# A change to a kernel

A Trainium2 kernel in raw Bass. Each change is traced through the code before it is run; then its result is given, and at the end why.

## The inputs

From the reference program:

~~~python
D_MODEL = 1024
BATCH = 1
SEQ = 512
DEPTH = 2
CHUNK = 64
Q_BLOCK = 128
N_HEADS = 4
HEAD_DIM = 128
BRANCH_W = N_HEADS * HEAD_DIM
RET_DK = HEAD_DIM
RET_DV = HEAD_DIM
GLA_DK = HEAD_DIM // 2
GLA_DV = HEAD_DIM
GLA_LOWRANK = 16
GLA_TAU = 16.0
FOX_D = HEAD_DIM
N_BRANCH = 3
D_FF = 2816
CONV_W = 3
ROPE_BASE = 10000.0
EPS = 1e-6
IN_SPLITS = (
    N_HEADS * RET_DK, N_HEADS * RET_DK, N_HEADS * RET_DV, N_HEADS * RET_DV,
    N_HEADS * GLA_DK, N_HEADS * GLA_DK, N_HEADS * GLA_DV, GLA_LOWRANK, N_HEADS * GLA_DV,
    N_HEADS * FOX_D, N_HEADS * FOX_D, N_HEADS * FOX_D, N_HEADS,
)
IN_W = sum(IN_SPLITS)
F32 = jnp.float32
N_MIXERS = 2
POOL_WINDOWS = (2, 4, 8, 16)
N_POOL_GROUPS = len(POOL_WINDOWS)
POOL_GROUP_DIM = D_MODEL // N_POOL_GROUPS
HEAD_DIM_2 = 64
N_HEADS_2 = D_MODEL // HEAD_DIM_2
D_ATTN = N_HEADS_2 * HEAD_DIM_2
ATTN_PATTERNS = ((128, 1), (512, 4), (2048, 16))
N_ATTN_GROUPS = len(ATTN_PATTERNS)
ROPE_THETA = 10000.0
NEG_INF = -1e30
def setup_inputs(seed=0):
    out = dict(first_inputs(seed))
    for name, value in second_inputs(seed + 1).items():
        if name != "x":
            out[name + "_2"] = value
    return out
def setup_inputs(seed=0):
    import zlib
    import numpy as np
    out = dict(_drawn_inputs(seed))
    spreads = {}
    factors = {'norm1_g': 4.917,
     'norm2_g': 5.738,
     'b_gla_a': 6.53,
     'b_fox_f': 6.911,
     'ret_norm_g': 8.0,
     'gla_norm_g': 8.0,
     'q_norm_g': 8.0,
     'k_norm_g': 8.0,
     'b_mg': 8.0,
     'b_conv': 8.0,
     'norm_mix_2': 8.0,
     'norm_ffn_2': 8.0,
     'pool_scale_2': 8.0,
     'attn_w_qkv_2': 3.392,
     'attn_w_out_2': 3.322}
    for name, (base, spread) in spreads.items():
        noise = np.random.default_rng([zlib.crc32(name.encode()), seed]).standard_normal(out[name].shape)
        drawn = base * np.exp(spread * noise) if base else spread * noise
        out[name] = jnp.asarray(drawn.astype(out[name].dtype))
    for name, factor in factors.items():
        out[name] = (out[name] * factor).astype(out[name].dtype)
    return out
~~~

## The kernel

This version passes the check below. Parts that the changes do not touch are left out, as marked.

~~~python
from contextlib import ExitStack
from itertools import chain
import concourse.bass as bass
import numpy as np
from concourse import mybir
F32 = mybir.dt.float32
F32R = mybir.dt.float32r
ALU = mybir.AluOpType
ACT = mybir.ActivationFunctionType
AXX = mybir.AxisListType.X
S = 512
D = 1024
# ... lines 13 to 104 left out
    def up(self, *keys):
        self.n += self.step
        for key in keys:
            key = key if isinstance(key, tuple) else (key,)
            if self.sure:
                assert self.table[key] == self.n, (self.sem, key)
            else:
                assert key not in self.table, key
            self.table[key] = self.n
        return self.sem, self.step
    def at(self, *key):
        if self.sure:
            return self.sem, self.table[key]
        return self.sem, 1
# ... lines 119 to 123 left out
    def wait_ge(self, *waits):
        for w in waits:
            if w is None:
                continue
            sem, value = w
            if self.met.get(id(sem), 0) < value:
                self.met[id(sem)] = value
                self.e.wait_ge(sem, value)
# ... lines 132 to 136 left out
class Marks:
    def __init__(self, sem):
        self.const = Mark(sem("const_set"))
        self.dense = Mark(sem("dense_product"))
        self.attn = Mark(sem("attention_product"))
# ... lines 142 to 146 left out
        self.aattn = Mark(sem("act_attention"))
        self.anorm = Mark(sem("act_norm"))
        self.vtake = Mark(sem("dve_evicted"))
        self.vattn = Mark(sem("dve_attention"))
# ... lines 151 to 170 left out
        self.I, self.T, self.out, self.m, self.raw, self.t, self.bank = I, T, out, marks, raw, t, bank
# ... lines 172 to 186 left out
        self.e, self.q, self.K, self.m, self.t, self.bank, self.I = e, Waits(e), K, K.m, K.t, K.bank, K.I
# ... lines 188 to 232 left out
    P.half_left = False
    for l in range(DEPTH):
        P.layer_begins(l)
        P.order = BIG4
# ... lines 237 to 240 left out
        P.order = ["b0", "b1"]
        weave(P.ret_attention(l), beside(P.fox_inputs(l), ada, 16))
        P.order = BIG3
# ... lines 244 to 250 left out
        P.order = BIG4
# ... lines 252 to 264 left out
        P.order = BIG3
    P.order = BIG4
# ... lines 267 to 277 left out
    P.order = BIG4
# ... lines 279 to 287 left out
class TensorSteps(Steps):
    def __init__(self, e, K):
        super().__init__(e, K)
        self.free = {b: None for b in K.bank}
# ... lines 292 to 327 left out
        self.free[b] = freed()
# ... lines 329 to 383 left out
    def head_rows(self, parts, ready, keys):
        e, q, ident = self.e, self.q, self.t["ident"]
        q.wait_ge(*ready, *[self.free[b] for b, _, _ in parts])
        for j in range(4):
            for b, r, row in parts:
                c = 32 * r + j
                r = slice(32 * r, 32 * r + 32)
                mm = e.matmul(self.bank[b][:, j * 128:j * 128 + 128], bc(ident[r, c:c + 1], 128), row[r, :], start=True,
                              stop=True)
        mm.then_inc(*self.m.stat.up(*keys))
    def spread(self, cols, b, ready, key, n=4):
        e, q = self.e, self.q
        q.wait_ge(ready, self.free[b])
        for r in range(n):
            mm = e.transpose(self.bank[b][:, r * 128:r * 128 + 128], bc(cols[:, r:r + 1], 128), self.t["ident"][:, :])
        mm.then_inc(*self.m.stat.up(key))
    def sums(self, nid, hf):
# ... lines 401 to 403 left out
        q.wait_ge(m.vnorm.at("ss", nid, 6, part_of(nid, 6, hf)), m.anorm.at("sq", nid, 7, part_of(nid, 7, hf)),
# ... lines 405 to 410 left out
        self.free[b] = m.anorm.at("sd", nid, hf)
# ... lines 412 to 422 left out
    def startup(self):
        e, q, m, t = self.e, self.q, self.m, self.t
        q.wait_ge(m.const.at("eps"))
        for j, n in ((4, 56), (0, 117), (1, 66), (2, 117), (3, 66)):
            b = ("s0", "s1")[j % 2]
            q.wait_ge(self.free[b], *[p.at(0) for p in m.par], m.con.at(0))
            e.transpose(self.bank[b][:, 0:n], t["PST"][0:n, j, :], t["ident"][0:n, 0:n]).then_inc(*m.stat.up(("par", j)))
# ... lines 430 to 435 left out
    def ada_row(self, i, b, gs=range(4)):
        e, q, m, t = self.e, self.q, self.m, self.t
        out = self.bank[b]
        q.wait_ge(m.anorm.at("ca"), self.free[b])
# ... lines 440 to 459 left out
        self.free[b] = m.vnorm.at("mod", 0, i)
    def first_sums(self):
        e, q, m, t = self.e, self.q, self.m, self.t
        st = self.bank["t1"]
        q.wait_ge(m.vnorm.at("ss", 0, 6, "w"), m.anorm.at("sq", 0, 7, "w"), self.free["t1"])
# ... lines 465 to 469 left out
        self.free["t1"] = m.anorm.at("sd", 0, 1)
# ... lines 471 to 519 left out
        self.free[b] = m.vnorm.at("mod", l, q_)
    def turn_x(self, ks):
        e, q, m, t = self.e, self.q, self.m, self.t
        for k in ks:
# ... lines 524 to 526 left out
            for r in range(4):
                mm = e.transpose(self.bank[b][:, r * 128:r * 128 + 128], t["XS"][:, r, k * 128:k * 128 + 128],
                                 t["ident"][:, :])
            mm.then_inc(*m.stat.up(("x", k)))
            self.free[b] = (m.vnorm if k % 2 else m.anorm).at("x", k)
# ... lines 532 to 545 left out
        e, q, m, t, bank, free = self.e, self.q, self.m, self.t, self.bank, self.free
# ... lines 547 to 581 left out
    def fox_inputs(self, l):
        m, t, bank = self.m, self.t, self.bank
# ... lines 584 to 590 left out
        for i in range(8):
            key = ("fq", l, i) if i < 4 else ("fk", l, i - 4)
# ... lines 593 to 611 left out
    def fox_norm(self, l):
        m, t = self.m, self.t
        for h in range(4):
            if h % 2 == 0:
# ... lines 616 to 621 left out
                for i in (h, 4 + h, 1 + h, 5 + h):
                    self.free[HEAD_BANKS[2 * (i % 2) + i // 4]] = m.vattn.at("fn", l, i)
            yield None
    def fox_attention(self, l):
        e, q, m, t, bank, free = self.e, self.q, self.m, self.t, self.bank, self.free
        steps = [(h, i) for h in range(4) for i in range(4)]
        def bias(h):
            q.wait_ge(m.vtake.at("cum", l), m.room.at("fbr", l), m.vnorm.at("bothR"), free["o"])
            e.matmul(bank["o"][:, :], bc(t["bothR"][64:128, h:h + 1], 128), t["FBR"][64:128, :], start=True,
                     stop=True).then_inc(*m.attn.up(("fc", l, h)))
            free["o"] = m.aattn.at("fc", l, h)
        def score(n):
            h, i = steps[n]
# ... lines 635 to 643 stand in the diff
            h, i = steps[n]
            b = f"t{n % 2}"
            q.wait_ge(m.vattn.at("fp", l, n), free[b])
            for j in range(i + 1):
                mm = e.transpose(bank[b][:, j * 128:j * 128 + 128], t["foxP"][:, n % 3, j * 128:j * 128 + 128],
                                 t["ident"][:, :])
            mm.then_inc(*m.attn.up(("ft", l, n)))
            free[b] = m.aattn.at("ft", l, n)
        def value(h):
            q.wait_ge(m.aattn.at("ft", l, 4 * h + 3), *[m.atake.at("fv", l, c, u) for c in range(2) for u in range(2)],
# ... lines 654 to 682 left out
        e, q, m, t, bank, free = self.e, self.q, self.m, self.t, self.bank, self.free
# ... lines 684 to 695 left out
        e, q, m, t, bank, free = self.e, self.q, self.m, self.t, self.bank, self.free
# ... lines 697 to 893 left out
    def attn_inputs(self):
# ... lines 895 to 899 left out
        def turn_values():
            for p in turned:
                b = self.take_bank(("avr", p))
                q.wait_ge(m.atake.at("avt", p), self.free[b])
                for n in range(4):
                    c = slice(n * 128, n * 128 + 128)
                    mm = e.transpose(self.bank[b][:, c], t["aV"][:, c], t["ident"][:, :])
# ... lines 907 to 943 left out
        e, q, m, t, bank, free = self.e, self.q, self.m, self.t, self.bank, self.free
# ... lines 945 to 954 left out
    def attn_turn(self, s):
        e, q, m, t, bank, free = self.e, self.q, self.m, self.t, self.bank, self.free
# ... lines 957 to 959 left out
        for hh in range(2):
            for j in range(nt):
                c = 128 * (hh * nt + j)
                mm = e.transpose(bank[b][:, c:c + 128], t["aP"][:, s % 3, hh, j * 128:j * 128 + 128], t["ident"][:, :])
        mm.then_inc(*m.attn.up(("at", s)))
        free[b] = m.aattn.at("at", s)
    def attn_value(self, s):
        e, q, m, t, bank, free = self.e, self.q, self.m, self.t, self.bank, self.free
# ... lines 968 to 985 left out
    def attn_order(self):
        e, q, m, t, bank, free = self.e, self.q, self.m, self.t, self.bank, self.free
        V = t["aG"]
        q.wait_ge(m.vattn.at("msum", 0), free["t1"])
        for n in range(4):
            for r in range(4):
                mm = e.matmul(bank["t1"][32 * n:32 * n + 32, r:r + 5:4], t["ident"][:, r:128:4], V[:, n:n + 5:4],
# ... lines 993 to 996 left out
        m, free = self.m, self.free
# ... lines 998 to 1002 left out
    def finish(self):
        e, q, m, t, bank, free = self.e, self.q, self.m, self.t, self.bank, self.free
        def turn(r, u):
# ... lines 1006 to 1008 left out
            for k in range(4 * u, 4 * u + 4):
                q.wait_ge(m.vnorm.at("y", 1) if r >= 2 and k == 7 else m.anorm.at("y", k, part_of(8, k, r // 2)))
                mm = e.transpose(bank[b][:, (k % 4) * 128:(k % 4) * 128 + 128], t["X"][:, k, r * 128:r * 128 + 128],
                                 t["ident"][:, :])
            mm.then_inc(*m.stat.up(("turned", i)))
            free[b] = m.anorm.at("row_out", i) if u else m.vnorm.at("row_out", i)
# ... lines 1015 to 1029 left out
class ScalarSteps(Steps):
# ... lines 1031 to 1034 left out
    def split(self, n):
        e, q, m, t, K = self.e, self.q, self.m, self.t, self.K
        while self.split_to <= n and self.split_to <= max(K.chunks, default=-1):
            c = self.split_to
            self.split_to += 1
            if c in K.chunks and K.chunks[c]["split"]:
                w = K.chunks[c]["width"]
                q.wait_ge(*K.loaded(c))
                e.activation(t["hi"][:, c % NSLOT, 0:w], K.raw[:, c % NSLOT, 0:w], ACT.Copy).then_inc(*m.hi.up(c))
# ... lines 1044 to 1080 left out
    def rstd(self, st, n, width, ready, out, key):
        self.q.wait_ge(ready)
        self.e.activation(out, st[:, 0:n], ACT.Sqrt, bias=self.t["eps"][:, 0:1], scale=1.0 / width).then_inc(*key)
    def square(self, nid, d, part, ready):
# ... lines 1085 to 1087 left out
        if d == 0:
            q.wait_ge(m.stat.at("sum", nid - 1, 1) if nid else None)
            e.activation(t["SS"][:, c], t["X"][:, 0, c], ACT.Square).then_inc(*m.anorm.up(("sq", nid, 0, part)))
# ... lines 1091 to 1093 left out
        e.activation(t["SQ"][:, d % 2, c], t["X"][:, d, c], ACT.Square).then_inc(*m.anorm.up(("sq", nid, d, part)))
# ... lines 1095 to 1099 left out
    def weigh(self, nid, d, part):
        t, c = self.t, cols_of(part)
        if nid == 8 and (d, part) != (7, 1):
            self.e.activation(t["X"][:, d, c], t["X"][:, d, c], ACT.Copy,
                              scale=t["PAR"][:, 544 + d:545 + d]).then_inc(*self.m.anorm.up(("y", d, part)))
    def x_norm(self, nid):
        e, q, m, t = self.e, self.q, self.m, self.t
        B = None if nid >= 4 else t["MOD"][:, nid // 2, 24 * (nid % 2):24 * (nid % 2) + 8]
        for hf in range(2):
            b = ("t1", "s1")[hf]
            c = halves_of(hf)
            self.rstd(self.bank[b], 2, D, m.stat.at("sum", nid, hf), t["RS"][:, 2 * hf:2 * hf + 2],
                      m.anorm.up(("sd", nid, hf)))
            yield None
            for k in range(KD):
                q.wait_ge(m.vnorm.at("nt", nid, hf, k))
                if B is None:
                    e.activation(t["HH"][:, k, c], t["NT"][:, k % 4, :], ACT.Copy).then_inc(*m.anorm.up(("hh", nid, hf, k)))
                else:
                    q.wait_ge(m.vnorm.at("mods", nid // 2, nid % 2))
                    e.activation(t["HH"][:, k, c], t["NT"][:, k % 4, :], ACT.Identity,
                                 bias=B[:, k:k + 1]).then_inc(*m.anorm.up(("hh", nid, hf, k)))
                if hf == 0 and k == 3:
                    yield None
            yield None
    def startup(self):
        e, q, m, t = self.e, self.q, self.m, self.t
        q.wait_ge(m.const.at("eps"))
        e.activation(t["RS"][:, 8:9], t["eps"][:, 0:1], ACT.Silu)
# ... lines 1129 to 1136 stand in the diff
            q.wait_ge(m.vnorm.at("nt", 0, 1, k))
            e.activation(t["HH"][:, k, :], t["NT"][:, 2 * (k % 2):2 * (k % 2) + 2, :].rearrange("p h c -> p (h c)"),
                         ACT.Identity, bias=t["MOD"][:, 0, k:k + 1]).then_inc(*m.anorm.up(("hh", 0, 1, k)))
    def prologue(self):
        m, t = self.m, self.t
        self.e.activation(t["RS"][:, 9:10], t["eps"][:, 0:1], ACT.Sqrt)
        self.turn_x(range(8))
        self.split(1)
        self.rstd(self.bank["t1"], 4, D, m.stat.at("sum", 0, 1), t["RS"][:, 0:4], m.anorm.up(("sd", 0, 0), ("sd", 0, 1)))
# ... lines 1146 to 1156 left out
    def turn_x(self, ks):
        e, q, m, t = self.e, self.q, self.m, self.t
        for k in ks:
            b = ("s0", "s1", "o", "t0")[k % 4]
            if k % 2 == 0:
                q.wait_ge(m.stat.at("x", k))
                e.activation(t["X"][:, k, :], self.bank[b][:, :], ACT.Copy).then_inc(*m.anorm.up(("x", k)))
            self.square(0, k, "w", (m.vnorm if k % 2 else m.anorm).at("x", k))
# ... lines 1165 to 1168 left out
    def rope(self, key, half, scale, tmp, kept, after=None):
# ... lines 1170 to 1172 left out
        for p in range(0, 128, 2 * half):
            for d, s in ((p, p + half), (p + half, p)):
                a = e.activation(tmp[d:d + half, :], out[s:s + half, :], ACT.Copy, scale=scale)
# ... lines 1176 to 1181 left out
    def ret_values(self, l, c):
        e, q, m, t = self.e, self.q, self.m, self.t
        def take(u):
# ... lines 1185 to 1188 left out
            e.activation(N, N, ACT.Copy, scale=-1.0 / 128).then_inc(*m.atake.up(("rvm", l, c, u)))
# ... lines 1190 to 1197 left out
        e, q, m, t, bank = self.e, self.q, self.m, self.t, self.bank
# ... lines 1199 to 1209 left out
    def fox_inputs(self, l):
# ... lines 1211 to 1217 left out
        e.activation(FFT[z, :], FFT[z, :], ACT.Exp, scale=-1.0).then_inc(*m.atake.up(("fexp", l)))
        q.wait_ge(m.atake.at("fexp", l))
        e.activation(FFT[z, :], FFT[z, :], ACT.Ln, bias=t["one"][z, 0:1]).then_inc(*m.atake.up(("fln", l)))
        for i in range(8):
            key = ("fq", l, i) if i < 4 else ("fk", l, i - 4)
# ... lines 1223 to 1228 left out
            if i == 2:
                q.wait_ge(m.vtake.at("scan", l), m.room.at("fbr", l))
                e.activation(t["FBR"][z, :], FFR[z, :], ACT.Copy, scale=-1.0).then_inc(*m.atake.up(("cumh", l)))
        for c in range(2):
            def take(u, c=c):
                key = ("fv", l, c, u)
                q.wait_ge(m.dense.at(*key), m.stat.at("fsum", l, 1))
                e.activation(t["fv"][:, 2 * u:2 * u + 2, c * 256:c * 256 + 256],
                             self.bank[self.K.where.get(key, "b0")][:, :].rearrange("p (t c) -> p t c", t=2),
                             ACT.Copy).then_inc(*m.atake.up(key))
# ... lines 1239 to 1245 left out
    def fox_attention(self, l):
        e, q, m, t, bank = self.e, self.q, self.m, self.t, self.bank
        P, PT = t["foxP"], t["foxT"]
        CB = [t["foxC0"], t["foxC1"]]
        steps = [(h, i) for h in range(4) for i in range(4)]
        def bias(h):
            q.wait_ge(m.attn.at("fc", l, h), m.vattn.at("fm", l, 4 * (h - 2) + 3) if h >= 2 else None)
            e.activation(CB[h % 2][:, :], bank["o"][:, :], ACT.Copy).then_inc(*m.aattn.up(("fc", l, h)))
# ... lines 1254 to 1258 left out
        def turned(n):
# ... lines 1260 to 1262 left out
            q.wait_ge(m.attn.at("ft", l, n), m.attn.at("fo", l, h - 2) if h >= 2 else None)
            e.activation(dst, bank[f"t{n % 2}"][:, 0:128 * (i + 1)].rearrange("p (j c) -> p j c", c=128),
                         ACT.Copy).then_inc(*m.aattn.up(("ft", l, n)))
        def value(h):
            q.wait_ge(m.attn.at("fo", l, h))
            e.activation(t["EfH"][:, h, :], bank["o"][:, :], ACT.Copy).then_inc(*m.aattn.up(("ef", l, h)))
# ... lines 1269 to 1280 left out
    def gla_inputs(self, l):
        e, q, m, t = self.e, self.q, self.m, self.t
        def keep_k(u):
            key = ("gk", l, u)
            q.wait_ge(m.dense.at(*key))
            e.activation(t["gk"][:, 2 * u:2 * u + 2, :],
                         self.bank[self.K.where.get(key, "b0")][:, :].rearrange("p (t c) -> p t c", t=2),
                         ACT.Copy).then_inc(*m.atake.up(key))
        yield from self.project_rows(keep_k)
        for c in range(2):
            def keep_v(u, c=c):
                key = ("gv", l, c, u)
                q.wait_ge(m.dense.at(*key))
                e.activation(t["gv"][:, 2 * u:2 * u + 2, c * 256:c * 256 + 256],
                             self.bank[self.K.where.get(key, "b0")][:, :].rearrange("p (t c) -> p t c", t=2),
                             ACT.Copy).then_inc(*m.atake.up(key))
            yield from self.project_rows(keep_v)
        for c in range(2):
# ... lines 1299 to 1301 left out
            e.activation(t["gq"][:, c, :], self.bank[self.K.where.get(key, "b0")][:, :], ACT.Copy,
                         scale=64 ** -0.5).then_inc(*m.atake.up(key))
    def gla_attention(self, l):
        e, q, m, t, bank = self.e, self.q, self.m, self.t, self.bank
# ... lines 1306 to 1310 left out
        for u in range(2):
            q.wait_ge(m.aattn.at("gabs", l, u))
            e.activation(TA[:, u, :], TA[:, u, :], ACT.Exp, scale=-1.0).then_inc(*m.aattn.up(("gexp", l, u)))
# ... lines 1314 to 1318 left out
        for u in range(2):
            q.wait_ge(m.attn.at("gd", l, u))
            e.activation(ED[:, u, :], bank[f"t{u}"][:, :], ACT.Exp, scale=1.0 / 16).then_inc(*m.aattn.up(("gd", l, u)))
        q.wait_ge(m.attn.at("ga", l))
        e.activation(AD[:, 0:16], bank["s0"][:, 0:16], ACT.Exp, scale=1.0 / 16).then_inc(*m.aattn.up(("ga", l)))
# ... lines 1324 to 1339 left out
    def gated(self, l, which):
# ... lines 1341 to 1343 left out
        for h in range(4):
# ... lines 1345 to 1349 left out
            e.activation(EH[:, h, :], G[:, h, :], ACT.Copy).then_inc(*m.atake.up(("gateh", l, which, h)))
    def mixing(self, l, dp, branches):
# ... lines 1352 to 1366 left out
        for d in (2 * dp, 2 * dp + 1) if n == 1 else ():
            q.wait_ge(m.vtake.at("mixed", l, d, 1))
            e.activation(t["MH"][:, d, :], t["MX"][:, d % 2, :], ACT.Copy).then_inc(*m.atake.up(("mh", l, d)))
# ... lines 1370 to 1403 left out
    def ffn_jobs(self, i, j):
        e, q, m, t = self.e, self.q, self.m, self.t
        f, b = j // 2, j // 2 % 2
        CB, PAR = t["CB"], t["PAR"]
        if j % 2:
            q.wait_ge(m.vtake.at("gateup", i, f))
            e.activation(t["FH"][:, f, :], CB[:, b, :], ACT.Copy).then_inc(*m.atake.up(("fh", i, f)))
# ... lines 1411 to 1414 left out
        if i >= 2:
            e.activation(CB[:, b, :], out[:, :], ACT.Silu).then_inc(*m.atake.up(("silu", i, f)))
# ... lines 1417 to 1419 left out
        e.activation(CB[:, b, :], out[:, :], ACT.Identity, scale=PAR[:, w2:w2 + 1],
                     bias=PAR[:, bias:bias + 1]).then_inc(*m.atake.up(("tap", i, f)))
        q.wait_ge(m.vtake.at("conv", i, f))
        e.activation(CB[:, b, :], CB[:, b, :], ACT.Silu).then_inc(*m.atake.up(("silu", i, f)))
    def ffn_up(self, i):
        yield from self.projects(range(2 * KF), (1, 3, 5, 7)[i], lambda j: self.ffn_jobs(i, j))
    def pool_mixer(self):
        e, q, m, t = self.e, self.q, self.m, self.t
        def high(d):
            q.wait_ge(m.vtake.at("mean", d))
            e.activation(t["PH"][:, d, :], self.bank[POOL_BANKS[d % 2]][:, :], ACT.Copy).then_inc(*m.atake.up(("ph", d)))
        def scaled(d):
            q.wait_ge(m.dense.at("z", d))
            e.activation(t["ZH"][:, d, :], self.bank[self.K.where.get(("z", d), "b0")][:, :], ACT.Copy,
                         scale=t["PAR"][:, 552 + d:553 + d]).then_inc(*m.atake.up(("z", d)))
        def take(j):
# ... lines 1436 to 1440 left out
            e.activation(t["U"][:, d % 2, 16:16 + S], self.bank[self.K.where.get(key, "b0")][:, :],
                         ACT.Copy).then_inc(*m.atake.up(key))
# ... lines 1443 to 1462 left out
    def attn_inputs(self):
# ... lines 1464 to 1470 left out
        def keep_rows(u):
            key = ("av", 0, u)
            q.wait_ge(m.dense.at(*key))
            e.activation(t["av"][:, 2 * u:2 * u + 2, 0:256],
                         self.bank[self.K.where.get(key, "b0")][:, :].rearrange("p (t c) -> p t c", t=2),
                         ACT.Copy).then_inc(*m.atake.up(key))
        def keep_tile(p):
            out = self.bank[self.K.where.get(("avt", p), "b0")]
            q.wait_ge(m.dense.at("avt", p), m.attn.at("avr", p - 1) if p > 2 else None)
            if p < 3:
                a = e.activation(t["aV"][:, :], out[:, :], ACT.Copy)
# ... lines 1482 to 1485 left out
        def turn_values():
            for p in turned:
                q.wait_ge(m.attn.at("avr", p))
                e.activation(t["av"][:, :, p * 128:p * 128 + 128],
                             self.bank[self.K.where.get(("avr", p), "b0")][:, :].rearrange("p (t c) -> p t c", t=4),
                             ACT.Copy).then_inc(*m.atake.up(("av", p, 0)))
# ... lines 1492 to 1527 left out
    def attn_heads(self):
        e, q, m, t, bank = self.e, self.q, self.m, self.t, self.bank
        def exp(s):
# ... lines 1531 to 1533 left out
            for hh in range(2):
                c = 4 * (2 * p + hh) + n
                P = t["aP"][:, s % 3, hh, 0:w]
                a = e.activation(P, P, ACT.Exp, scale=-1.0, bias=t["aM"][:, c:c + 1], accum_out=t["aDEN"][:, c:c + 1])
            a.then_inc(*m.aattn.up(("ae", s)))
        def turned(s):
# ... lines 1540 to 1542 left out
            e.activation(t["aPT"][:, c:c + w], bank[f"t{s % 2}"][:, 0:w], ACT.Copy).then_inc(*m.aattn.up(("at", s)))
        def value(s):
            p, n = PAIRS[s]
            if n == 3:
                q.wait_ge(m.attn.at("ao", s))
                e.activation(t["MO"][:, p, :], bank["o"][:, :],
                             ACT.Copy).then_inc(*m.aattn.up(("mo", p)))
# ... lines 1550 to 1567 left out
    def attn_merge(self):
        e, q, m, t = self.e, self.q, self.m, self.t
        for p in range(8):
            q.wait_ge(m.vattn.at("mo", p))
            e.activation(t["YH"][:, p, :], t["aT"][:, p % 2, :], ACT.Copy).then_inc(*m.aattn.up(("yh", p)))
    def finish(self):
        e, q, m, t, bank = self.e, self.q, self.m, self.t, self.bank
        def store(r):
            i = 2 * r + 1
            q.wait_ge(m.stat.at("turned", i), m.vnorm.at("r", 8, r // 2))
            e.activation(t["OT"][:, r, 512:1024], bank[TURN_BANKS[r][1]][:, :], ACT.Copy,
                         scale=t["RS"][:, r:r + 1]).then_inc(*m.anorm.up(("row_out", i)))
# ... lines 1580 to 1593 left out
class VectorSteps(Steps):
# ... lines 1595 to 1626 left out
    def x_update(self, nid, d, part, gate):
# ... lines 1628 to 1632 left out
        if gate is None:
            a = e.tensor_tensor(X[:, d, c], out[:, c], X[:, d, c], ALU.add)
        else:
            a = e.scalar_tensor_tensor(out=X[:, d, c], in0=out[:, c], scalar=gate[:, d:d + 1], in1=X[:, d, c],
                                       op0=ALU.mult, op1=ALU.add)
        a.then_inc(*m.vnorm.up(("x", nid, d, part)))
        self.add_late(nid, d, part)
    def add_late(self, nid, d, part):
        e, q, m, t = self.e, self.q, self.m, self.t
        if self.late is not None:
            dd, pp, before = self.late
            c = cols_of(pp)
            q.wait_ge(m.anorm.at("sq", nid, dd, pp), before)
            e.tensor_tensor(t["SS"][:, c], t["SS"][:, c], t["SQ"][:, dd % 2, c], ALU.add).then_inc(
# ... lines 1647 to 1649 left out
        if d == 0:
            self.summed = m.anorm.at("sq", nid, 0, part)
        elif d < KD - 1:
            self.late = (d, part, self.summed)
    def x_norm(self, nid):
        e, q, m, t = self.e, self.q, self.m, self.t
        X, HH, HL, NT, PAR = t["X"], t["HH"], t["HL"], t["NT"], t["PAR"]
# ... lines 1657 to 1660 left out
        for hf in range(2):
            RS = t["RS"][:, 2 * hf:2 * hf + 2]
            q.wait_ge(m.anorm.at("sd", nid, hf))
# ... lines 1664 to 1667 left out
            for k in range(KD + 1):
# ... lines 1669 to 1673 left out
                if k:
                    j = k - 1
                    q.wait_ge(m.anorm.at("hh", nid, hf, j))
                    if B is None:
                        a = e.tensor_tensor(HL[:, j, c], NT[:, j % 4, :], HH[:, j, c].bitcast(F32), ALU.subtract)
                    else:
                        a = e.scalar_tensor_tensor(out=HL[:, j, c], in0=NT[:, j % 4, :], scalar=B[:, j:j + 1],
                                                   in1=HH[:, j, c].bitcast(F32), op0=ALU.add, op1=ALU.subtract)
# ... lines 1682 to 1685 left out
    def startup(self):
# ... lines 1687 to 1693 left out
        e.tensor_tensor(t["bothR"][:, :], t["ident"][:, 96:100], t["ident"][:, 64:68], ALU.add).then_inc(
            *m.vnorm.up(("bothR",)))
    def ada_add(self, l, q_):
# ... lines 1697 to 1700 left out
        e.tensor_tensor(t["MOD"][:, l, a:z], self.out_of(("col", l, q_))[:, 0:z - a], t["PAR"][:, c + a:c + z],
                        ALU.add).then_inc(*m.vnorm.up(*[("mod", l, r) for r in rows]))
    def first_mods(self, i):
# ... lines 1704 to 1708 left out
        e.tensor_tensor(pairs(t["MOD"][:, 0, 0:16])[:, :, two], pairs(self.out_of(("col", 0, i))[:, 0:4]),
                        pairs(t["PAR"][:, c:c + 16])[:, :, two], ALU.add).then_inc(*m.vnorm.up(("mod", 0, i)))
        q.wait_ge(m.vnorm.at("mod", 0, i))
        e.scalar_tensor_tensor(out=t["NA"][:, 0, two], in0=t["MOD"][:, 0, 8 + 2 * i:10 + 2 * i], scalar=1.0,
                               in1=t["PAR"][:, g:g + 2], op0=ALU.add, op1=ALU.mult).then_inc(
# ... lines 1714 to 1719 left out
    def prologue(self):
# ... lines 1721 to 1724 left out
        q.wait_ge(m.anorm.at("sd", 0, 1))
        e.reciprocal(t["RS"][:, 0:4], t["RS"][:, 0:4]).then_inc(*m.vnorm.up(("r", 0, 0), ("r", 0, 1)))
        self.first_low(2)
    def first_low(self, n):
# ... lines 1729 to 1731 left out
        e.tensor_tensor(t["lo"][:, n, 0:1024], self.K.raw[:, n, 0:1024], t["hi"][:, n, 0:1024].bitcast(F32),
                        ALU.subtract).then_inc(*m.vnorm.up(("lo", n)))
    def first_tiles(self):
# ... lines 1735 to 1743 left out
        def low(k):
            q.wait_ge(m.anorm.at("hh", 0, 1, k))
            e.scalar_tensor_tensor(out=t["HL"][:, k, :], in0=NT[k % 2], scalar=B[:, k:k + 1],
                                   in1=HH[:, k, :].bitcast(F32), op0=ALU.add, op1=ALU.subtract).then_inc(
# ... lines 1748 to 1755 left out
    def ada(self, l, q_):
        e, q, m, t = self.e, self.q, self.m, self.t
        AA, CA = t["AA"], t["CA"]
        for g in range(4):
# ... lines 1760 to 1763 left out
            for k in range(2):
                kk = 2 * g + k
                done = [("ada", l, q_, kk)] + ([("chunk", n)] if k and g < 3 else [])
                if kk == 0:
                    q.wait_ge(m.anorm.at("ca"), m.stat.at("col", 0, 3) if (l, q_) == (0, 4) else
                              m.vnorm.at("ada", *((l, q_ - 1) if q_ else (l - 1, 11)), "s"))
                    a = e.tensor_scalar(AA[:, :], raw[:, 0:512], CA[:, 0:1], None, ALU.mult)
                else:
                    q.wait_ge(m.vnorm.at("ada", l, q_, kk - 1))
                    a = e.scalar_tensor_tensor(out=AA[:, :], in0=raw[:, k * 512:k * 512 + 512], scalar=CA[:, kk:kk + 1],
                                               in1=AA[:, :], op0=ALU.mult, op1=ALU.add)
# ... lines 1775 to 1789 left out
    def ada_sums(self, l, q_, n, room):
# ... lines 1791 to 1796 left out
        e.tensor_reduce(t["AS"][:, 16 * i:16 * i + 16], room.rearrange("p (b i) -> p b i", i=32), AXX, ALU.add).then_inc(
# ... lines 1798 to 1806 left out
    def mods(self, l, which):
# ... lines 1808 to 1811 left out
        e.scalar_tensor_tensor(out=t["NA"][:, 2 * l + which, :], in0=t["MOD"][:, l, s + 8:s + 16], scalar=1.0,
                               in1=t["PAR"][:, c:c + 8], op0=ALU.add, op1=ALU.mult).then_inc(
# ... lines 1814 to 1816 left out
    def rope(self, key, dst, scale, tmp, cos, sin):
        self.rope_cos(key, dst, scale, cos, self.m.cos.at(key[1]), self.m.atake.at(*key))
        self.rope_sin(key, dst, dst, tmp, tmp, sin, self.m.sin.at(key[1]))
    def rope_cos(self, key, dst, scale, cos, table, more):
        self.q.wait_ge(self.m.dense.at(*key), table, more)
        self.e.scalar_tensor_tensor(out=dst, in0=self.out_of(key)[:, :], scalar=scale, in1=cos, op0=ALU.mult,
                                    op1=ALU.mult).then_inc(*self.m.vtake.up(("cosine", *key)))
    def rope_sin(self, key, dst, src, tmp, swapped, sin, table):
# ... lines 1825 to 1828 left out
        e.tensor_tensor(dst, src, swapped, ALU.add).then_inc(*m.vtake.up(key))
# ... lines 1830 to 1836 left out
    def ret_values(self, l, c):
        e, q, m, t = self.e, self.q, self.m, self.t
        def take(u):
# ... lines 1840 to 1842 left out
            e.tensor_reduce(N, self.out_of(key)[:, :].rearrange("p (n c) -> p n c", c=128), AXX,
                            ALU.add).then_inc(*m.vtake.up(("rvs", l, c, u)))
        yield from self.project_rows(take)
    def ret_attention(self, l):
        e, q, m, t, bank = self.e, self.q, self.m, self.t, self.bank
# ... lines 1848 to 1871 left out
    def fox_inputs(self, l):
# ... lines 1873 to 1880 left out
        e.tensor_scalar(FFR[z, :], out[z, :], t["BF"][z, l:l + 1], None, ALU.add).then_inc(*m.vtake.up(("small", l)))
        for i in range(8):
            key = ("fq", l, i) if i < 4 else ("fk", l, i - 4)
# ... lines 1884 to 1888 left out
            if i == 1:
                q.wait_ge(m.atake.at("fln", l), m.vtake.at("small", l))
                e.scalar_tensor_tensor(out=FFT[z, :], in0=FFR[z, :], scalar=0.0, in1=FFT[z, :], op0=ALU.min,
                                       op1=ALU.subtract).then_inc(*m.vtake.up(("logf", l)))
                q.wait_ge(m.vtake.at("logf", l))
                e.tensor_tensor_scan(FFR[z, :], bc(one, S), FFT[z, :], 0.0, ALU.mult, ALU.add).then_inc(
                    *m.vtake.up(("scan", l)))
            if i == 3:
                q.wait_ge(m.atake.at("cumh", l), m.room.at("fbr", l))
                e.scalar_tensor_tensor(out=t["FBR"][64:68, :], in0=FFR[z, :], scalar=-1.0,
                                       in1=t["FBR"][z, :].bitcast(F32), op0=ALU.mult, op1=ALU.subtract).then_inc(
# ... lines 1900 to 1905 left out
    def fox_roots(self, l, k):
        R = self.t["foxR"][:, k, :]
        self.q.wait_ge(self.m.aattn.at("fsd", l, k))
        self.e.reciprocal(R, R).then_inc(*self.m.vattn.up(("fr", l, k)))
    def fox_norm(self, l):
        e, q, m, t, bank = self.e, self.q, self.m, self.t, self.bank
        PAR, GQ = t["PAR"], t["GQ"]
        cq, ck = pcol(l, "q_norm_g"), pcol(l, "k_norm_g")
        e.tensor_scalar(GQ[:, 0:1], PAR[:, cq:cq + 1], 128 ** -0.5, None, ALU.mult).then_inc(*m.vattn.up(("gq", l)))
        for h in range(4):
            for i, dst, col in ((h, t["fq"], GQ[:, 0:1]), (4 + h, t["fk"], PAR[:, ck:ck + 1])):
                b = HEAD_BANKS[2 * (h % 2) + i // 4]
                q.wait_ge(m.stat.at("fspread", l, i), m.vattn.at("gq", l), m.vtake.at(("fq", "fk")[i // 4], l, h))
                e.scalar_tensor_tensor(out=dst[:, h, :], in0=dst[:, h, :], scalar=col, in1=bank[b][:, :], op0=ALU.mult,
                                       op1=ALU.mult).then_inc(*m.vattn.up(("fn", l, i)))
            yield None
    def fox_attention(self, l):
        e, q, m, t, bank = self.e, self.q, self.m, self.t, self.bank
        P, M, R = t["foxP"], t["foxM"], t["foxD"]
        CB = [t["foxC0"], t["foxC1"]]
        steps = [(h, i) for h in range(4) for i in range(4)]
# ... lines 1927 to 1937 stand in the diff
            e.reciprocal(R[:, n:n + 1], R[:, n:n + 1]).then_inc(*m.vattn.up(("frec", l, n)))
            q.wait_ge(m.vattn.at("frec", l, n))
            e.tensor_scalar(P[:, n % 3, 0:w], P[:, n % 3, 0:w], R[:, n:n + 1], None, ALU.mult).then_inc(
                *m.vattn.up(("fp", l, n)))
        def value(h):
# ... lines 1943 to 1953 stand in the diff
    def gla_inputs(self, l):
        yield from self.project_rows(lambda u: None)
        for c in range(2):
            yield from self.project_rows(lambda u: None)
        for c in range(2):
            yield from self.tile()
    def gla_attention(self, l):
        e, q, m, t, bank = self.e, self.q, self.m, self.t, self.bank
        LA, TA, ED, AD, SA, GO = t["LA"], t["TA"], t["ED"], t["AD"], t["SA"], t["GO"]
        yield None
        for u in range(2):
            q.wait_ge(m.aattn.at("gln", l, u))
            e.scalar_tensor_tensor(out=LA[:, u, :], in0=bank[f"s{u}"][:, :], scalar=0.0, in1=TA[:, u, :], op0=ALU.min,
                                   op1=ALU.subtract).then_inc(*m.vattn.up(("la", l, u)))
# ... lines 1968 to 1976 left out
        for p2 in range(2):
            q.wait_ge(m.attn.at("gkv", l, p2), m.aattn.at("ga", l))
            for n in range(8):
                for hh in range(2):
# ... lines 1981 to 1985 left out
                    else:
                        q.wait_ge(m.vattn.at("gs", l, p2, n - 1, hh))
                        a = e.scalar_tensor_tensor(out=SA[r, p2, n, :], in0=SA[r, p2, n - 1, :],
                                                   scalar=AD[r, p2 * 8 + n:p2 * 8 + n + 1], in1=kv, op0=ALU.mult,
                                                   op1=ALU.add)
# ... lines 1991 to 2009 left out
    def gated(self, l, which):
# ... lines 2011 to 2013 left out
        for h in range(4):
# ... lines 2015 to 2018 left out
            e.tensor_tensor(EL[:, h, :], G[:, h, :], EH[:, h, :].bitcast(F32), ALU.subtract).then_inc(
                *m.vtake.up(("gated", l, which, h)))
    def mixing(self, l, dp, branches):
        e, q, m, t = self.e, self.q, self.m, self.t
        SG, MX = t["SG"], t["MX"]
        for n in branches:
# ... lines 2025 to 2027 left out
            for u in range(2):
# ... lines 2029 to 2036 left out
                else:
                    e.tensor_tensor(SG[:, u, :], out[:, :], SG[:, u, :], ALU.mult).then_inc(*m.vtake.up(("br", l, d, n)))
                    q.wait_ge(m.vtake.at("br", l, d, n))
                    e.tensor_tensor(MX[:, u, :], MX[:, u, :], SG[:, u, :], ALU.add).then_inc(
                        *m.vtake.up(("mixed", l, d, n)))
        for d in (2 * dp, 2 * dp + 1) if n == 1 else ():
            q.wait_ge(m.atake.at("mh", l, d))
            e.tensor_tensor(t["ML"][:, d, :], MX[:, d % 2, :], t["MH"][:, d, :].bitcast(F32), ALU.subtract).then_inc(
# ... lines 2045 to 2079 left out
    def ffn_jobs(self, i, j):
        e, q, m, t = self.e, self.q, self.m, self.t
        f, b = j // 2, j // 2 % 2
        CB = t["CB"]
        if j % 2:
            key = ("gateup", i, f)
            q.wait_ge(m.dense.at(*key), m.atake.at("silu", i, f))
            e.tensor_tensor(CB[:, b, :], CB[:, b, :], self.out_of(key)[:, :], ALU.mult).then_inc(*m.vtake.up(key))
            q.wait_ge(m.atake.at("fh", i, f))
            e.tensor_tensor(t["FL"][:, f, :], CB[:, b, :], t["FH"][:, f, :].bitcast(F32), ALU.subtract).then_inc(
                *m.vtake.up(("ff", i, f)))
        elif i < 2:
# ... lines 2092 to 2095 left out
            e.scalar_tensor_tensor(out=CB[:, b, 1:S], in0=out[:, 0:S - 1], scalar=tap(1), in1=CB[:, b, 1:S],
                                   op0=ALU.mult, op1=ALU.add).then_inc(*m.vtake.up(("conv1", i, f)))
            q.wait_ge(m.vtake.at("conv1", i, f))
            e.scalar_tensor_tensor(out=CB[:, b, 2:S], in0=out[:, 0:S - 2], scalar=tap(0), in1=CB[:, b, 2:S],
                                   op0=ALU.mult, op1=ALU.add).then_inc(*m.vtake.up(("conv", i, f)))
    def ffn_up(self, i):
        yield from self.projects(range(2 * KF), (1, 3, 5, 7)[i], lambda j: self.ffn_jobs(i, j))
    def pool_mixer(self):
        e, q, m, t = self.e, self.q, self.m, self.t
        e.memset(t["U"][:, :, 0:16], 0.0).then_inc(*m.vtake.up(("none",)))
        def low(d):
            q.wait_ge(m.atake.at("ph", d))
            e.tensor_tensor(t["PL"][:, d, :], self.bank[POOL_BANKS[d % 2]][:, :], t["PH"][:, d, :].bitcast(F32),
                            ALU.subtract).then_inc(*m.vtake.up(("p", d)))
        def scaled(d):
            q.wait_ge(m.atake.at("z", d))
            e.scalar_tensor_tensor(out=t["ZL"][:, d, :], in0=self.out_of(("z", d))[:, :],
                                   scalar=t["PAR"][:, 552 + d:553 + d], in1=t["ZH"][:, d, :].bitcast(F32),
                                   op0=ALU.mult, op1=ALU.subtract).then_inc(*m.vtake.up(("z", d)))
        def take(j):
# ... lines 2116 to 2121 left out
            q.wait_ge(m.atake.at("pool", d), m.vtake.at("none"),
                      m.vtake.at("p", POOL_IN[j - 2]) if j >= 2 else m.anorm.at("sd", 4, 1))
            e.tensor_tensor_scan(W[:, :], self.out_of(("pool", d))[:, :], U[:, 16 - w:16 - w + S], 0.0, ALU.add,
                                 ALU.subtract).then_inc(*m.vtake.up(("sum", d)))
# ... lines 2126 to 2129 left out
            e.scalar_tensor_tensor(out=W[:, :], in0=W[:, :], scalar=1.0 / w, in1=U[:, 16:16 + S], op0=ALU.mult,
                                   op1=ALU.subtract).then_inc(*m.vtake.up(("mean", d)))
# ... lines 2132 to 2185 left out
    def attn_heads(self):
        e, q, m, t, bank = self.e, self.q, self.m, self.t, self.bank
        M, DEN, R = (t[x] for x in ("aM", "aDEN", "aR"))
# ... lines 2189 to 2191 left out
        def top(s):
# ... lines 2193 to 2195 left out
            for hh in range(2):
                k = 4 * (2 * p + hh) + n
                a = e.tensor_tensor_reduce(t["aP"][:, s % 3, hh, 0:w], bank[f"s{hh}"][:, 0:w],
                                           attn_mask(t, 2 * p + hh, n), 1.0, 3e38, ALU.add, ALU.min, M[:, k:k + 1])
            a.then_inc(*m.vattn.up(("am", s)))
        def scale(s):
# ... lines 2202 to 2206 left out
            for hh in range(2):
                k = 4 * (2 * p + hh) + n
                P = t["aP"][:, s % 3, hh, 0:w]
                a = e.tensor_scalar(P, P, R[:, k:k + 1], None, ALU.mult)
            a.then_inc(*m.vattn.up(("ap", s)))
        for i in range(ATTN_STEPS):
# ... lines 2213 to 2217 left out
            if 1 <= i < 33:
                scale(i - 1)
# ... lines 2220 to 2231 left out
    def lse_top(self, g):
        e, q, m, t = self.e, self.q, self.m, self.t
        V, M, LT = t["aG"], t["aM"], t["aLT"]
# ... lines 2235 to 2237 left out
        e.tensor_reduce(V[:, 8 * g:8 * g + 4], self.lse_view(M, g), AXX, ALU.min).then_inc(*m.vattn.up(("mtop", g)))
        q.wait_ge(m.vattn.at("mtop", g))
        top = V[:, 8 * g:8 * g + 4].unsqueeze(2).to_broadcast([128, 4, h1 - h0])
        e.tensor_tensor(self.lse_view(LT, g), top, self.lse_view(M, g), ALU.subtract).then_inc(*m.vattn.up(("mdiff", g)))
    def lse_sum(self, g):
        e, q, m, t = self.e, self.q, self.m, self.t
        V, DEN, LT = t["aG"], t["aDEN"], t["aLT"]
# ... lines 2245 to 2250 left out
        e.tensor_reduce(V[:, 8 * g + 4:8 * g + 8], self.lse_view(LT, g), AXX, ALU.add).then_inc(*m.vattn.up(("msum", g)))
    def group_views(self):
        W, V = self.t["aL"], self.t["aG"]
# ... lines 2254 to 2256 left out
    def group_tops(self):
# ... lines 2258 to 2262 left out
        e.tensor_tensor(share, W.unsqueeze(1).to_broadcast([128, 3, 4]), tops, ALU.subtract).then_inc(
            *m.vattn.up(("mgap",)))
    def group_shares(self):
# ... lines 2266 to 2270 left out
        e.tensor_reduce(W, share.rearrange("p g n -> p n g"), AXX, ALU.add).then_inc(*m.vattn.up(("mtot",)))
# ... lines 2272 to 2274 left out
        e.tensor_tensor(share, share, W.unsqueeze(1).to_broadcast([128, 3, 4]), ALU.mult).then_inc(
            *m.vattn.up(("mal",)))
    def attn_merge(self):
        e, q, m, t, bank = self.e, self.q, self.m, self.t, self.bank
# ... lines 2279 to 2281 left out
        for p in range(9):
# ... lines 2283 to 2290 left out
            if p:
                q.wait_ge(m.aattn.at("yh", p - 1))
                e.tensor_tensor(t["YL"][:, p - 1, :], F[:, (p - 1) % 2, :], t["YH"][:, p - 1, :].bitcast(F32),
                                ALU.subtract).then_inc(*m.vattn.up(("y", p - 1)))
    def finish(self):
        e, q, m, t, bank = self.e, self.q, self.m, self.t, self.bank
# ... lines 2297 to 2301 left out
        def root(hf):
            RS = t["RS"][:, 2 * hf:2 * hf + 2]
            q.wait_ge(m.anorm.at("sd", 8, hf))
# ... lines 2305 to 2311 left out
        q.wait_ge(m.anorm.at("sq", 8, 7, 1))
# ... lines 2313 to 2319 left out
def pool_program(e, K):
# ... lines 2321 to 2323 left out
    for n, chunk in sorted(K.chunks.items()):
# ... lines 2325 to 2328 left out
        e.tensor_tensor(t["lo"][:, s, 0:w], K.raw[:, s, 0:w], t["hi"][:, s, 0:w].bitcast(F32), ALU.subtract).then_inc(
# ... lines 2330 to 2337 left out
def sync_program(e, K):
# ... lines 2339 to 2341 left out
        before = n - NSLOT
# ... lines 2343 to 2389 left out
    for r in range(4):
        q.wait_ge(m.vnorm.at("row_out", 2 * r), m.anorm.at("row_out", 2 * r + 1))
        e.dma_start(K.out[0, r * 128:r * 128 + 128, :], t["OT"][:, r, :]).then_inc(*m.stored[r].up(0))
    q.wait_ge(*[s.at(0) for s in m.stored])
def places(nc):
    with ExitStack() as ctx:
# ... lines 2396 to 2398 left out
        at = [base]
        t = {}
        def fixed(name, shape, dt=F32):
            n = int(np.prod(shape[1:])) * 4
            t[name] = nc.alloc_sbuf_tensor_at(name, shape, dt, offset=at[0])
            at[0] += (n + 31) // 32 * 32
        fixed("X", [128, 8, S])
        t["OT"] = nc.alloc_sbuf_tensor_at("OT", [128, 4, D], F32, offset=at[0])
        fixed("HH", [128, 8, S], F32R)
        fixed("HL", [128, 8, S], F32R)
        raw = nc.alloc_sbuf_tensor_at("raw", [128, NSLOT, 1024], F32, offset=at[0])
        fixed("lo", [128, NSLOT, 1024], F32R)
        fixed("hi", [128, NSLOT, 1024], F32R)
        fixed("CON", [128, CON_W])
        c = 0
        for name, n in CON:
            t[name] = t["CON"][:, c:c + n]
            c += n
        t["causal"] = t["window"][:, 128:256]
        for name, n in (("PAR", 640), ("ones", 2), ("eps", 2),
                        ("CA", 8), ("RS", 16), ("GQ", 2), ("BF", 2), ("foxM", 16), ("foxD", 16),
# ... lines 2420 to 2427 stand in the diff
        fixed("NA", [128, 4, 8])
        fixed("aG", [128, 24])
        fixed("AA", [128, S])
        fixed("AS", [128, 64])
        big = (at[0] + 127) // 128 * 128
        assert big + 49 * TB <= nc.sbuf_usable_end, big + 49 * TB - nc.sbuf_usable_end
        def area(name, tile, shape, dt=F32):
            t[name] = nc.alloc_sbuf_tensor_at(name, shape, dt, offset=big + int(tile * TB))
            assert big + int(tile * TB) + int(np.prod(shape[1:])) * 4 <= big + 49 * TB, name
        area("SQ", 44, [128, 2, S])
# ... lines 2438 to 2445 left out
        area("fq", 12, [128, 4, S])
        area("fk", 16, [128, 4, S])
# ... lines 2448 to 2456 left out
        area("retS", 28, [128, 4, S])
        area("fqS", 16, [128, 4, S])
        area("fkS", 20, [128, 4, S])
        area("foxR", 32, [128, 2, 128])
        area("retR", 34, [128, 128])
        area("GLR", 46, [128, S])
        area("FBR", 46, [128, S], F32R)
        area("FFR", 47, [128, S])
        area("FFT", 48, [128, S])
        area("foxP", 36, [128, 3, S])
# ... lines 2467 to 2472 stand in the diff
        area("SA", 36, [128, 2, 8, 128])
        area("GO", 20, [128, 4, S])
        area("ErH", 12, [128, 4, S], F32R)
        area("ErL", 16, [128, 4, S], F32R)
        area("EgH", 0, [128, 4, S], F32R)
        area("EgL", 4, [128, 4, S], F32R)
        area("LA", 36, [128, 2, S])
        area("TA", 38, [128, 2, S])
        area("ED", 41, [128, 2, S])
        area("glaS", 41, [128, 4, S])
# ... lines 2483 to 2490 left out
        area("CB", 44, [128, 2, S])
# ... lines 2492 to 2509 left out
        bank = {b: ctx.enter_context(nc.psum_tensor(b, [128, S], F32))
                for b in ("b0", "b1", "b2", "s0", "s1", "t0", "t1", "o")}
        return ctx.pop_all(), t, raw, bank
def build(nc, I, T, out):
    stack, t, raw, bank = places(nc)
# ... lines 2515 to 2568 left out
~~~

## The check

Each version is built for the chip and then run in the instruction-level simulator with its race detector on. The run must end, and the outputs must be finite and agree with the reference within bounds. A version can fail by a data race, a semaphore race, a deadlock, NaN or inf, wrong values, a read of memory that it has not written, or a refusal by the build. The simulator fills memory that was never written with NaN and refuses most reads of bytes that still belong to an earlier tile.

## Change 1, to the kernel above

~~~diff
--- before.py
+++ after.py
@@ -635,9 +635,8 @@
             b = f"s{n % 2}"
             w = 128 * (i + 1)
             o = bank[b]
-            q.wait_ge(m.vattn.at("fn", l, h), m.vattn.at("fn", l, 4 + h), free[b], m.anorm.at("causalR"))
-            e.matmul(o[:, 0:w], t["fq"][:, h, i * 128:w], t["fk"][:, h, 0:w], start=True, stop=False)
-            e.matmul(o[:, i * 128:w], t["identR"][:, :], t["causalR"][:, :], start=False,
+            q.wait_ge(m.vattn.at("fn", l, h), m.vattn.at("fn", l, 4 + h), free[b])
+            e.matmul(o[:, 0:w], t["fq"][:, h, i * 128:w], t["fk"][:, h, 0:w], start=True,
                      stop=True).then_inc(*m.attn.up(("fs", l, n)))
             free[b] = m.vattn.at("fm", l, n)
         def turn(n):
@@ -1129,8 +1128,6 @@
         q.wait_ge(m.vnorm.at("par", 4))
         e.activation(t["CA"][:, :], t["PAR"][:, 512 + 48:512 + 56], ACT.Silu).then_inc(*m.anorm.up(("ca",)))
         q.wait_ge(m.con.at(0))
-        e.activation(t["identR"][:, :], t["ident"], ACT.Copy).then_inc(*m.anorm.up(("identR",)))
-        e.activation(t["causalR"][:, :], t["causal"], ACT.Copy, scale=-1.0).then_inc(*m.anorm.up(("causalR",)))
     def high(self, ks):
         e, q, m, t = self.e, self.q, self.m, self.t
         for k in ks:
@@ -1927,11 +1924,25 @@
         def top(n):
             h, i = steps[n]
             w = 128 * (i + 1)
-            q.wait_ge(m.attn.at("fs", l, n), m.aattn.at("fc", l, h), m.attn.at("ft", l, n - 3) if n >= 3 else None)
-            e.tensor_tensor_reduce(P[:, n % 3, 0:w], bank[f"s{n % 2}"][:, 0:w], CB[h % 2][:, 0:w], 1.0, -3e38, ALU.add,
-                                   ALU.max, M[:, n:n + 1]).then_inc(*m.vattn.up(("fm", l, n)))
+            d = w - 128
+            q.wait_ge(m.attn.at("fs", l, n), m.vattn.at("fcm", l, h), m.attn.at("ft", l, n - 3) if n >= 3 else None)
+            if i:
+                e.tensor_tensor_reduce(P[:, n % 3, 0:d], bank[f"s{n % 2}"][:, 0:d], CB[h % 2][:, 0:d], 1.0, -3e38, ALU.add,
+                                       ALU.max, t["foxM2"][:, n:n + 1]).then_inc(*m.vattn.up(("fmo", l, n)))
+            e.tensor_tensor_reduce(P[:, n % 3, d:w], bank[f"s{n % 2}"][:, d:w], t["foxCM"][:, h % 2, d:w], 1.0, -3e38,
+                                   ALU.add, ALU.max, M[:, n:n + 1]).then_inc(*m.vattn.up(("fm", l, n)))
             q.wait_ge(m.vattn.at("fm", l, n))
+            if i:
+                e.tensor_tensor(M[:, n:n + 1], M[:, n:n + 1], t["foxM2"][:, n:n + 1], ALU.max).then_inc(
+                    *m.vattn.up(("fmax", l, n)))
+                q.wait_ge(m.vattn.at("fmax", l, n))
             e.tensor_scalar(M[:, n:n + 1], M[:, n:n + 1], -1.0, None, ALU.mult).then_inc(*m.vattn.up(("fneg", l, n)))
+        def masked(h):
+            q.wait_ge(m.aattn.at("fc", l, h))
+            e.tensor_tensor(t["foxCM"][:, h % 2, :].rearrange("p (b c) -> p b c", b=4),
+                            CB[h % 2][:, :].rearrange("p (b c) -> p b c", b=4),
+                            t["causal"].unsqueeze(1).to_broadcast([128, 4, 128]), ALU.subtract).then_inc(
+                *m.vattn.up(("fcm", l, h)))
         def scale(n):
             w = 128 * (steps[n][1] + 1)
             q.wait_ge(m.aattn.at("fe", l, n))
@@ -1943,11 +1954,14 @@
             q.wait_ge(m.aattn.at("ef", l, h))
             e.tensor_tensor(t["EfL"][:, h, :], bank["o"][:, :], t["EfH"][:, h, :].bitcast(F32), ALU.subtract).then_inc(
                 *m.vattn.up(("ef", l, h)))
+        masked(0)
         for n in range(19):
             if n < 16:
                 top(n)
             if 1 <= n <= 16:
                 scale(n - 1)
+            if n in (1, 7, 11):
+                masked((n + 1) // 4 + (n == 1))
             if n >= 6 and n % 4 == 2:
                 value((n - 6) // 4)
             yield None
@@ -2420,8 +2434,7 @@
                         ("AD", 16), ("RVM", 16), ("aM", 64), ("aLT", 64), ("aDEN", 64), ("aR", 64), ("aL", 16)):
             fixed(name, [128, n])
         fixed("WA", [128, 256])
-        fixed("identR", [128, 128], F32R)
-        fixed("causalR", [128, 128], F32R)
+        fixed("foxM2", [128, 16])
         fixed("bothR", [128, 4], F32R)
         t["one"] = t["ones"]
         fixed("MOD", [128, 2, 48])
@@ -2467,6 +2480,7 @@
         area("foxT", 39, [128, 7 * S])
         area("foxC0", 31, [128, S])
         area("foxC1", 35, [128, S])
+        area("foxCM", 8, [128, 2, S])
         area("gk", 0, [128, 4, 256])
         area("gv", 2, [128, 4, S])
         area("gq", 6, [128, 2, S])
~~~

### Trace

1. The diff, in order.
- PE `score(n)`: drops the second matmul (`identR` by `causalR`) and the wait on `m.anorm.at("causalR")`. The remaining matmul gets `start=True, stop=True` in `s{n % 2}`.
- ACT `startup`: drops the two activations that wrote `identR` and `causalR`, with their `anorm` marks.
- DVE `top(n)`: splits one reduce into an off-diagonal part (`foxM2`, mark `fmo`) and a diagonal part (`foxCM`, mark `fm`), then adds a max (`fmax`).
- DVE `masked(h)`: new, writes `foxCM[:, h % 2, :]`, mark `fcm`.
- DVE loop: calls `masked(0)` up front, then more at n in (1, 7, 11).
- `places`: two fixed tiles become `foxM2` [128,16]; `foxCM` [128,2,S] is added at area tile 8.

2. Is the arithmetic the same? Before, `causalR` was `causal` scaled by -1.0, and the identity product added it to columns `i*128:w`. Now `masked` forms C - `causal` in each of four 128-column blocks, and `top` adds block `d:w`, with d = w - 128 = 128 i. For i=0: d=0, w=128, no off part. For i=2: d=256, w=384, off part 0:256. For i=3: d=384, w=512. The same columns get the same term, and everything in `P[:, n % 3, 0:w]` is written. The row maximum is the maximum of both parts. Values agree up to rounding.

3. PSUM. Does the single matmul leave a proper group? It covers `o[:, 0:w]` in one instruction that clears the bits and overwrites, so nothing accumulates onto old data. Width is at most 512 fp32, one bank. The bank is released by `free[b] = m.vattn.at("fm", l, n)`. `fmo` and `fm` increment the same `vattn` count, so the value of `fm` is reached only once `fmo` has also incremented. Both reads of `s0` or `s1` are covered.

4. The waits inside `top`. The Trainium skill, on the Vector engine, warns that a small statistic read by the next DVE instruction can be stale without a semaphore. Reduce `fm` is followed by `q.wait_ge(m.vattn.at("fm", l, n))`, whose count includes `fmo`, before the max reads `M` and `foxM2`. The max increments `fmax`, waited on before the negation. For i=0 the negation follows the wait on `fm` directly. At n=0, `foxM2` column 0 is neither written nor read; at n=1 it is written before use. Every statistic read is fenced.

5. Do `foxCM` and CB hold the right head? The calls at n in (1, 7, 11) give (2//4)+1 = 1, 8//4 = 2 and 12//4 = 3. Head 1 is used from n=4, head 2 from n=8, head 3 from n=12. So each `masked(h)` precedes its `top`, and `top` waits on `m.vattn.at("fcm", l, h)`. `masked(2)` overwrites slot 0 at n=7; the last reader is `top(3)`, whose `fm` was waited on. `masked(3)` overwrites slot 1 after `top(11)`; its last reader `top(7)` was fenced too.
`top` no longer waits on `aattn` "fc", yet reads CB in the off part. `masked(h)` waits for that mark on the same engine first, so the write is seen.

6. Is CB overwritten too early? ACT `bias(h)` waits on `m.vattn.at("fm", l, 4 * (h - 2) + 3)`. For h=2 that is `fm` of 3. `masked(0)` and the off parts of n=1..3 increment before it, so the count covers all CB readers. For h=3 it is `fm` of 7, after `masked(1)` at n=1. Closed.

7. Deadlock: DVE now waits on "fc" of head 1 at n=1 instead of n=4, of head 2 at n=7 instead of n=8, and of head 3 at n=11 instead of n=12. Does one of these wait on later DVE work?
- Head 2: `bias(2)` on ACT needs `fm` of 3, already met at n=7. If bank "o" first has to be evicted by `value(0)`, DVE does that at n=6, before n=7.
- Head 3: needs `fm` of 7 and possibly `value(1)`, done by DVE at n=10, before n=11.
- Head 1: PE `bias(1)` needs bank "o" free, which after head 0 is "fc" of 0 on ACT, and `FBR`. ACT `bias(1)` has no DVE wait since h < 2. The place where PE and ACT call `bias(1)` is left out. The call points 1, 7, 11 fit biases 0 and 1 at the start and `bias(h + 2)` after `value(h)`. No printed line forms a cycle.

8. The builder's marks. `up` asserts table values in the sure pass; the new names `fmo`, `fmax` and `fcm` are each raised once per key: (l, n) for i>0, and (l, h). No key repeats.

9. Operands. In `masked`, the inputs are a four-block view of CB and `causal` unsqueezed and broadcast to [128,4,128], the form used by `group_tops`; all are fp32 in SBUF starting at partition 0, so there is no quadrant mismatch. The reduces take one PSUM input and one SBUF input, within the limit of one PSUM tensor. `causal` is a slice of `CON`; DVE `startup` already reads `ident` from `CON`. Whether `identR` or `causalR` has another user is in left-out lines; the printed transposes all use `ident`.

10. Space. Fixed memory falls by 1024 bytes and grows by 64 per partition, so the limit is not approached. `foxCM` takes tiles 8 and 9, well below 49.

11. Who else holds tiles 8 to 10 during fox attention? Printed: `gk` 0-2, `gv` 2-6, `gq` 6-8 (exclusive), `EgH` 0-4, `EgL` 4-8, `fq` 12-16, `fk` 16-20, `foxP` 36-39, `foxT` 39-46. None overlaps. `fv`, `EfH`, `EfL` and most of the retention tiles are in left-out lines. `fv` waits on "fsum" of 1, which fits a place over `fkS` at 20. `foxC0` at 31 and `foxC1` at 35 are the last slots of two four-tile areas at 28 and 32, which would fit `EfH` and `EfL`, whose head 3 is written when both C tiles are dead. The retained retention output then needs four tiles, either 24-28 or 8-12; the printed lines do not decide. If it were at 8, `masked` would corrupt it. If retention queries, keys and values fill 0-12 with the output at 24, tile 8 is dead here.

12. If retention data at 8 is dead, is its last read ordered before `masked(0)`? `masked(0)` waits on "fc" of 0 from ACT, which waits on a PE matmul issued after retention attention's matmuls, and matmuls complete in program order per the Trainium skill on the Tensor engine. PE readers are ordered.

13. Weighing. No fault follows from the printed lines. The riskiest new access is the write of `foxCM` at tile 8; the printed areas end at 8 or start at 12, and the hidden ones leave a real doubt. The second is the earlier wait for head 1, which `bias(1)` on ACT meets without any DVE mark. A pass is the likeliest result, with a fault next through an occupied tile 8.

Verdict before the run: it passes the check (chance of passing: 73 in 100).

### Result

The version passed the check. It also gave the right result on a Trainium2 chip.

## Why change 1 passed

A near version deadlocked:

~~~text
DeadlockException: Deadlock detected!
simulate(): machine quiescent with 41 timeline(s) still parked — deadlock:
  core 0 I-17689: parked on SemWait { wait: SyncWait { sync_type: semaphore, id: 111, ant_name: Some("dve_attention"), wait_mode: sem_ge_imm, wait_value: Some(84), wait_reg: None }, receive_overhead_ns: 7 }
  core 0 I-21233: parked on SemWait { wait: SyncWait { sync_type: semaphore, id: 111, ant_name: Some("dve_attention"), wait_mode: sem_ge_imm, wait_value: Some(83), wait_reg: None }, receive_overhead_ns: 8 }
[cut]
~~~

From that version to this one:

~~~diff
--- before.py
+++ after.py
@@ -1959,8 +1959,8 @@
             if n < 16:
                 top(n)
-            if n in (1, 8, 12):
-                masked((n + 3) // 4 if n > 1 else 1)
             if 1 <= n <= 16:
                 scale(n - 1)
+            if n in (1, 7, 11):
+                masked((n + 1) // 4 + (n == 1))
             if n >= 6 and n % 4 == 2:
                 value((n - 6) // 4)
~~~

The riskiest place is where `masked(h)` stands relative to the first `top(n)` of its head. `top(n)` now waits on `m.vattn.at("fcm", l, h)`, a mark raised by `masked(h)` on the same Vector queue. That queue is in order (the Trainium skill), so `masked(h)` has to be issued before `top(4 * h)`.

The loop calls `top(n)` first. In the near version `if n in (1, 8, 12)` put `masked(2)` behind `top(8)` and `masked(3)` behind `top(12)`. Step 8 belongs to head 2, so `top(8)` waits for an increment that stands behind it in its own queue.

The message shows two waits on `dve_attention`, for 84 and 83. If the count stands at 81, `top(8)` would raise `fm` to 82 and `fneg` to 83, and `masked(2)` would raise `fcm` to 84. So 84 is likely the Vector engine in `top(8)` and 83 likely ScalarE waiting for `fneg`. The message names neither engine, and the base count is not printed.

`if n in (1, 7, 11)` issues heads 1, 2 and 3 before `top(4)`, `top(8)` and `top(12)`, and `masked(0)` precedes the loop. Moving earlier does not close another cycle through CB: `bias(2)` needs `fm` of 3 and `bias(3)` needs `fm` of 7, both raised by then. Slot reuse also holds: `top(3)` and `top(7)` are the last readers.

The trace in hindsight. The forecast was right. Step 5 decided it: it computed heads 1, 2 and 3 for n = 1, 7, 11 and found each `masked(h)` ahead of its `top`. Step 7 added that the earlier waits on `fc` need no later Vector work in the printed lines. Neither step said that one iteration later would make the Vector queue wait on itself, and step 13 ranked tile 8 and the head 1 wait above this placement. Steps 7, 11 and 12 leaned on left-out lines: where `bias(1)` is called, and who holds tiles 8 and 9. The run shows no hang and no harm from that area in the tested program; it does not show which tiles lie there.

To carry over. When a change makes a step wait on a mark raised by a new helper on the same in-order queue, work out for each call the iteration and the position inside it, and check that the helper is issued before the first step that waits for it.
